# A change to a kernel

A Trainium2 kernel in raw Bass. Each change is traced through the code before it is run; then its result is given, and at the end why.

## The inputs

From the reference program:

~~~python
D_MODEL = 2048
BATCH = 1
SEQ = 256
DEPTH = 1
PLE_DIM = 256
R_HEADS = 16
R_HEAD = 64
R_WIDTH = R_HEADS * R_HEAD
DECAY_LORA = 64
AAA_LORA = 64
GATE_LORA = 160
R_GN_EPS = 64e-5
RWKV_COLS = 3 * R_WIDTH + DECAY_LORA + AAA_LORA + GATE_LORA
M_HEADS = 8
M_QK = 64
M_V = 128
M_WIDTH = M_HEADS * M_V
CONV_K = 4
CHUNK = 128
M_NORM_EPS = 1e-6
MLSTM_COLS = 2 * M_HEADS * M_QK + 2 * M_WIDTH + 2 * M_HEADS
GATE_COLS = 2 * D_MODEL
IN_COLS = RWKV_COLS + MLSTM_COLS + GATE_COLS
N_GROUPS = 4
EXPERTS_PER_GROUP = 8
N_EXPERTS = N_GROUPS * EXPERTS_PER_GROUP
TOP_K = 2
D_EXPERT = 512
MOE_BLOCK = 128
LN_EPS = 1e-5
ALPHA = (2 * DEPTH) ** 0.25
BETA = (8 * DEPTH) ** -0.25
F32 = jnp.float32
DEPTH_2 = 2
CHUNK_2 = 64
N_LEFT_CHUNKS = 8
BAND = (N_LEFT_CHUNKS + 1) * CHUNK_2
A_HEADS = 16
A_HEAD_DIM = 64
A_WIDTH = A_HEADS * A_HEAD_DIM
MAX_REL = 128
N_REL = 2 * MAX_REL + 1
S5_WIDTH = D_MODEL // 2
S5_GROUP = 16
S5_GROUPS = S5_WIDTH // S5_GROUP
S5_STATE = 64
DT_MIN = 0.001
def setup_inputs(seed=0):
    out = dict(first_inputs(seed))
    for name, value in second_inputs(seed + 1).items():
        if name != "x":
            out[name + "_2"] = value
    return out
def setup_inputs(seed=0):
    import zlib
    import numpy as np
    out = dict(_drawn_inputs(seed))
    spreads = {}
    factors = {'w_w2': 8.0,
     'a0': 8.0,
     'w_a2': 3.093,
     'k_k': 8.0,
     'k_a': 8.0,
     'r_k': 4.726,
     'lnx_w': 8.0,
     'lnx_b': 8.0,
     'conv_b': 8.0,
     'i_bias': 55.023,
     'f_bias': 34.712,
     'mh_w': 8.0,
     'b_gate': 8.0,
     'ln1_b': 4.366,
     'b_rg': 8.0,
     'b_re': 8.0,
     'ln2_b': 4.585,
     'norm_even_g_2': 6.531,
     'rel_bias_2': 4.551,
     's5_lambda_re_2': 64.0,
     's5_lambda_im_2': 58.488,
     's5_log_dt_2': 61.32,
     's5_b_re_2': 64.0,
     's5_b_im_2': 64.0,
     's5_c_re_2': 64.0,
     's5_c_im_2': 64.0,
     'w_glu_2': 4.812,
     'b_glu_2': 64.0,
     'norm_odd_g_2': 2.888}
    for name, (base, spread) in spreads.items():
        noise = np.random.default_rng([zlib.crc32(name.encode()), seed]).standard_normal(out[name].shape)
        drawn = base * np.exp(spread * noise) if base else spread * noise
        out[name] = __import__('jax').numpy.asarray(drawn.astype(out[name].dtype))
    for name, factor in factors.items():
        out[name] = (out[name] * factor).astype(out[name].dtype)
    return out
~~~

## The kernel

This version passes the check below. Parts that the changes do not touch are left out, as marked.

~~~python
import math
from itertools import chain
from contextlib import ExitStack
import concourse.bass as bass
from concourse import mybir
F32 = mybir.dt.float32
F32R = mybir.dt.float32r
ALU = mybir.AluOpType
ACT = mybir.ActivationFunctionType
AX = mybir.AxisListType
CAP = 64
LORA = ("w_w2", "w_a2", "w_g2")
ROWS = ("w_if", "w_f")
# ... lines 14 to 148 left out
class Work(Engine):
# ... lines 150 to 155 left out
    def split_to(self, j):
        w = self.stream
        while self.split_n < min(j, len(w.known), self.limit):
# ... lines 159 to 165 left out
            src = w.slot(i, spec)
            hi, lo = w.views(i, spec)
            if self.name == "act":
                self.wait_ge(("landed", w.tag, i), before is not None and ("used", w.tag, before) or None)
                self.activation(hi, src, ACT.Copy, event=("hi", w.tag, i))
            else:
                self.wait_ge(("hi", w.tag, i), before is not None and ("used", w.tag, before) or None)
                self.tt(lo, src, hi.bitcast(F32), ALU.subtract, event=("halved", w.tag, i))
    def more(self, n):
        self.split_to(self.split_n + n)
# ... lines 176 to 254 left out
def build(nc, I, out, plan=None, last=False):
    with ExitStack() as ctx:
# ... lines 257 to 295 left out
        xT = [blocks[:, :, h, :] for h in range(2)]
# ... lines 297 to 302 left out
        PB, QB, RB, BB = tm(1024), tm(1024), tm(1024), tm(1024)
# ... lines 304 to 330 left out
        sig_, aa, kk, Y, G = A1, A2, A3, A1, A2
# ... lines 332 to 342 left out
        rw = alloc(8 * 256).rearrange("p (k t) -> p k t", t=256)
# ... lines 344 to 350 left out
        colz = alloc(48).rearrange("p (b k h) -> p b k h", b=2, k=3)
# ... lines 352 to 378 left out
        x1T = xT
# ... lines 380 to 409 left out
        hT_ = xT
# ... lines 411 to 414 left out
        yT = uT
# ... lines 416 to 452 left out
        oTo = [fm_r(4) for _ in range(2)]
        oTo += [[at(markh + 2048 * i + 1024 * h, 1024, F32R).rearrange("p (k t) -> p k t", t=256) for h in range(2)]
                for i in range(2)]
        oTk = [[oTo[k // 4][h][:, k % 4, :] for k in range(16)] for h in range(2)]
        fr = at(invm_at, 768).rearrange("p (k t) -> p k t", t=256)
        bf = cols[:, 3:4]
        scso = [alloc(1536) for _ in range(2)]
        pro = alloc(1536).rearrange("p (j t) -> p j t", j=12)
        mxso = [alloc(32).rearrange("p (k b h) -> p k b h", k=4, b=2) for _ in range(2)]
        forget = [alloc(1536).rearrange("p (h x) -> p h x", h=4) for _ in range(2)]
        f_rows = nc.dram_tensor("f_rows", (16, 256), F32, kind="Internal").ap()
        F = [fr[0:16, k, :] for k in range(3)]
        rwt, hn = at(markh + 4096, 2048), at(markh + 8192, 4096).rearrange("p (b c) -> p b c", b=2)
        beside = {"colz": 6, "s0": 6, "num0": 2, "kt": 1, "c": 1, "s1": 1, "num1": 3, "in": 2, "br": 10}
        def hd(v):
            return v.rearrange("p b (h n) -> p b h n", n=64)
        def two(v, n):
            return v.unsqueeze(1).broadcast_to([128, 2, n])
        def half(v):
            return v.rearrange("p (b n) -> p b n", b=2)
        def hsel(j):
            return 2 * (j % 4) + j // 4
        ACROSS = (0, 4, 1, 5, 2, 6, 3, 7)
        def token_part(z, c, plain=False):
            if plain:
                return z[:, :, 512 * c:512 * c + 512].rearrange("p b (q j) -> p b j q", j=16)
            return z.rearrange("p b (j q) -> p b j q", j=16)[:, :, :, 32 * c:32 * c + 32]
        def tensor_program(e):
            pe = Tensor(e, counts, ring, stream, ident)
            def turn_columns(key, src, j, *after, of=(0, 1, 2, 3)):
                v = pe.take(key, j, of=of).rearrange("p (b k t) -> p b k t", b=2, k=4)
                pe.wait_ge(*after)
                for b in range(2):
                    for k in range(4):
                        pe.tr(v[:, b, k, :], src[:, b, 512 * j + 128 * k:512 * j + 128 * k + 128],
                              event=(key, j) if b == 1 and k == 3 else None)
            def turn_into(key, src, C, *after):
                for j in range(C // 512):
                    turn_columns(key, src, j, *after)
            def pieces_a(p, key, xt, KT, wn, c0, ncols, *after, bias=None, ex=None, of=(0, 1, 2, 3), halves="dve",
                         start=()):
                split = isinstance(xt, list)
                for ci, c in enumerate(range(0, ncols, 512)):
                    n = min(512, ncols - c)
                    v = half(p.take(key, ci, of=of))[:, :, 0:n]
                    p.wait_ge(*after)
                    if bias is not None:
                        for b in range(2):
                            p.mm(v[:, b, :], ones[0:1, 0:128], bias[0:1, c:c + n], True, False)
                    steps = start if start and ci == 0 else [(g0, ()) for g0 in range(0, KT, 2)]
                    for i, (g0, ready) in enumerate(steps):
                        p.wait_ge(*ready)
                        j, hi, lo_ = p.piece(wn, ex, 128 * g0, 2, c0 + c, n, halved=split and halves)
                        for b in range(2):
                            tb = slice(128 * b, 128 * b + 128)
                            for k in range(2):
                                st, sp = bias is None and i + k == 0, i == KT // 2 - 1 and k == 1
                                done = ("used", p.stream.tag, j) if b == 1 and k == 1 else None
                                if split:
                                    xh, xl = [z[g0 + k][:, tb] if isinstance(z, list) else z[:, g0 + k, tb] for z in xt]
                                    p.mm(v[:, b, :], xh, hi[:, k, :], st, False)
                                    p.mm(v[:, b, :], xh, lo_[:, k, :], False, False)
                                    p.mm(v[:, b, :], xl, hi[:, k, :], False, sp, event=done)
                                else:
                                    p.mm(v[:, b, :], xt[:, g0 + k, tb], hi[:, k, :], st, sp, event=done)
                        if i == KT // 2 - 1:
                            p.names((key, ci))
                        yield
            def pieces_b(key, xt, KT, wn, c0, ncols, *after, first=0, of=(0, 1, 2, 3), halves="dve"):
                split = isinstance(xt, list)
                for ci in range(first, first + ncols // 512):
                    c = c0 + 512 * ci
                    v = pe.take(key, ci, of=of).rearrange("p (m t) -> p m t", m=4)
                    pe.wait_ge(*after)
                    for g0 in range(0, KT, 2):
                        j, hi, lo_ = pe.piece(wn, None, 128 * g0, 2, c, 512, halved=split and halves)
                        for m in range(4):
                            cm = slice(128 * m, 128 * m + 128)
                            for k in range(2):
                                st, sp = g0 + k == 0 and m % 2 == 0, g0 + k == KT - 1
                                done = ("used", "s", j) if m == 3 and k == 1 else None
                                if split:
                                    xh, xl = xt[0][:, g0 + k, :], xt[1][:, g0 + k, :]
                                    pe.mm(v[:, m, :], hi[:, k, cm], xh, st, False)
                                    pe.mm(v[:, m, :], hi[:, k, cm], xl, False, False)
                                    pe.mm(v[:, m, :], lo_[:, k, cm], xh, False, sp, event=done)
                                else:
                                    pe.mm(v[:, m, :], hi[:, k, cm], xt[:, g0 + k, :], st, sp, event=done)
                        if g0 == KT - 2:
                            pe.names((key, ci))
                        yield
# ... lines 544 to 546 left out
            def proj_b(*args, **kw):
                for _ in pieces_b(*args, **kw):
                    pass
            def some(work, n):
                for _ in range(n):
                    next(work, None)
            def lora(key, wname, parts, *after, of=(0, 1, 2, 3)):
# ... lines 554 to 559 left out
                for c in range(2):
                    v = half(pe.take(key, c, of=of))
                    pe.wait_ge(("ur.loraT",), *after)
# ... lines 563 to 569 left out
            def rows_of(key, wn, xt, n, halves, *after, of=(0, 1, 2, 3)):
                ps = pe.take(key, of=of)
                pe.wait_ge(*after)
                j, hi, lo_ = pe.piece(wn, None, 0, 16, 0, n, halved=halves)
                o = ps[0:n, 0:256]
                for k in range(16):
                    pe.mm(o, hi[:, k, :], xt[0][:, k, :], k == 0, False)
                    pe.mm(o, hi[:, k, :], xt[1][:, k, :], False, False)
                    pe.mm(o, lo_[:, k, :], xt[0][:, k, :], False, k == 15, event=("used", "s", j) if k == 15 else None)
                pe.names((key,))
            def rwkv_inputs():
                two_of = (2, 3)
                def columns(ci):
                    n = min(512, 3360 - 512 * ci)
                    return pieces_a(pe, f"ur{ci}", xT, 16, "w_in", 512 * ci, n, of=(0, 1))
# ... lines 585 to 590 left out
                pe.wait_ge(("ur.gates",))
# ... lines 592 to 622 left out
            def rwkv():
                rest = chain(pieces_b("ml.qk", xT, 16, "w_in", 3360, 1024, of=(0,)),
                             pieces_a(pe, "ml.v", xT, 16, "w_in", 4384, 1024, of=(0,)),
                             pieces_a(pe, "ml.o", xT, 16, "w_in", 5424, 1024, of=(0,)))
                some(rest, 5)
                for b in range(2):
                    for hg in range(2):
                        rwkv_half(b, hg, rest)
            def rwkv_half(b, hg, rest):
# ... lines 632 to 639 left out
                def grid(key, lf, rf, *after):
                    v = take(*key, of=(1,)).rearrange("p (h t) -> p h t", h=8)
                    pe.wait_ge(*after)
# ... lines 643 to 659 left out
                for two_ in range(2):
                    ps = take(*K("rw.fm", two_))
                    pe.wait_ge(("rw.scaled",))
                    for j in range(8):
                        src = (RB, BB, QB, PB)[2 * two_ + j // 4]
                        pe.tr(ps[:, 128 * j:128 * j + 128],
                              src[:, b, 512 * hg + 128 * (j % 4):512 * hg + 128 * (j % 4) + 128],
                              event=K("rw.fm", two_) if j == 7 else None)
                some(rest, 2)
# ... lines 669 to 681 left out
                some(rest, 1)
# ... lines 683 to 690 left out
                some(rest, 1)
                for l in range(1, 6):
# ... lines 693 to 715 left out
                    if l < 5:
                        some(rest, 1)
# ... lines 718 to 727 left out
                    for d in range(2):
                        pd = slice(64 * d, 64 * d + 64)
                        pe.mm(ps[pd, 64 * j:64 * j + 64], XT[pd, j, :], nmv8[pd, j, :], True, True,
                              event=K("rw.u1") if j == 7 and d else None)
                for j in range(8):
                    pe.mm(ps[0:64, 512 + 64 * j:576 + 64 * j], L21[last, j, :], XT[last, j, :], True, True,
                          event=K("rw.xl") if j == 7 else None)
                some(rest, 1)
                ps = take(*K("rw.u2"))
                pe.wait_ge(K("rw.u1c"), K("rw.xlc"))
                for j in range(8):
                    pe.mm(ps[64:128, 64 * j:64 * j + 64], LT[first, j, :], nu8[first, j, :], True, True,
                          event=K("rw.u2") if j == 7 else None)
                some(rest, 1)
                ps = take(*K("rw.y"))
                pe.wait_ge(K("rw.uc"), K("rw.r1c"), K("rw.r2c"))
                if b == 1:
                    states_into(ps, row(rT))
                for q in range(4):
                    for a_ in range(2):
                        o = ps[:, 512 * a_ + 64 * q:512 * a_ + 64 * q + 64]
                        pe.mm(o, R1[:, 4 * a_ + q, :], vh[:, head(a_, q), :], b == 0, False)
                        pe.mm(o, R2[:, 4 * a_ + q, :], nu8[:, 4 * a_ + q, :], False, True,
                              event=K("rw.y") if a_ and q == 3 else None)
                if b == 0:
                    ps = take(*K("rw.z"))
                    kh, bh = [z[:, 0, :].rearrange("p (h n) -> p h n", n=64) for z in (QB, BB)]
                    for q in range(4):
                        o = [ps[64 * a_:64 * a_ + 64, 512 * a_ + 64 * q:512 * a_ + 64 * q + 64] for a_ in range(2)]
                        for a_ in range(2):
                            pe.mm(o[a_], kh[:, head(a_, q), :], vh[:, head(a_, q), :], True, False)
                        for a_ in range(2):
# ... lines 760 to 767 stand in the diff
                    v = take("ml.e", b).rearrange("p (h t) -> p h t", h=8)
                    pe.wait_ge(("ml.rr", 1), ("ml.sel",))
                    for j in range(8):
                        pe.mm(v[:, j, :], selm[0:8, hsel(j), :], R[6][:, 128 * b:128 * b + 128], True, True,
                              event=("ml.e", b) if j == 7 else None)
                def scores(b):
                    tb = slice(128 * b, 128 * b + 128)
                    v = take("ml.s", b).rearrange("p (h t) -> p h t", h=8)
                    pe.wait_ge(("ml.qs",))
                    for j in ACROSS:
                        pa, q = slice(64 * (j // 4), 64 * (j // 4) + 64), j % 4
                        pe.mm(v[:, j, :], qs[1][pa, q, tb], qs[0][pa, q, tb], True, True,
                              event=("ml.s", b) if j == 7 else None)
                def sums(b):
                    v, ps2 = take("ml.num", b).rearrange("p (h n) -> p h n", h=8), take("ml.den", b)
                    pe.wait_ge(("ml.ec", b), ("ml.v.c", 1))
                    for j in range(8):
                        h = hsel(j)
# ... lines 786 to 792 stand in the diff
                    for k in range(3):
                        pe.tr(ps[:, 24 * b + 8 * k:24 * b + 8 * k + 8], rr[0:8, b, k, :],
                              event=("ml.colz",) if b + k == 3 else None)
                maxima(0)
                some(rest, beside["s0"])
                scores(0)
                some(rest, beside["num0"])
                sums(0)
                some(rest, beside["kt"])
                ps = take("ml.kt")
                for q in range(4):
                    pe.tr(ps[:, 128 * q:128 * q + 128], qs[1][:, q, 0:128], event=("ml.kt",) if q == 3 else None)
                some(rest, beside["c"])
                ps, ps2 = take("ml.c"), take("ml.c2")
                pe.wait_ge(("ml.kg",))
                for j in ACROSS:
                    h = hsel(j)
                    pa, q = slice(64 * (j // 4), 64 * (j // 4) + 64), j % 4
                    pe.mm(ps[pa, 512 * (j // 4) + 128 * q:512 * (j // 4) + 128 * q + 128],
                          kg[:, 64 * h:64 * h + 64], vhm[:, 0, h, :], True, True)
                for j in ACROSS:
                    h = hsel(j)
                    pa, q = slice(64 * (j // 4), 64 * (j // 4) + 64), j % 4
                    pe.mm(ps2[pa, 512 * (j // 4) + q:512 * (j // 4) + q + 1], kg[:, 64 * h:64 * h + 64],
                          ones[:, 0:1], True, True, event=("ml.c",) if j == 7 else None)
                some(rest, beside["s1"])
                maxima(1)
                scores(1)
                some(rest, beside["num1"])
                sums(1)
                some(rest, beside["in"])
                ps, ps2 = take("ml.in"), take("ml.in2")
                pe.wait_ge(("ml.cst",))
# ... lines 826 to 832 left out
                some(rest, beside["br"])
# ... lines 834 to 951 left out
            def beyond():
                p = Tensor(e, counts, rest_ring, rest_stream, ident)
                p.stage("rest")
# ... lines 955 to 1010 left out
            def even():
# ... lines 1012 to 1038 left out
                rest = chain(queries(),
# ... lines 1040 to 1043 left out
                             native_b("s5.glu", yT, "w_glu_2", 0, 1024, (0, 1)))
# ... lines 1045 to 1071 left out
                for j in range(8):
                    some(rest, 2)
# ... lines 1074 to 1077 left out
                    some(rest, 4)
                    if j < 7:
                        b_times_u(j + 1)
                    some(rest, 2)
                some(rest, 1)
                y_of(7)
                some(rest, 1)
# ... lines 1085 to 1099 left out
                some(rest, 1)
                for u in range(4):
                    if u < 3:
                        scores(u + 1)
                        if u == 2:
                            pe.wait_ge(("s5.yT",))
                        some(rest, 7 if u else 4)
# ... lines 1107 to 1109 left out
                    some(rest if u < 3 else out, 1)
# ... lines 1111 to 1121 left out
            def odd():
                queries = pieces_b("od.q", hT_, 16, "w_in_odd_2", 0, 2048, of=(0, 1))
# ... lines 1124 to 1133 left out
                rows_of("od.f", "w_f", hT_, 16, "dve", of=(2, 3))
# ... lines 1135 to 1144 left out
                            pe.mm(o[:, 0:128], qTo[:, h, 0:128], kTo[:, h, 0:128], True, True)
                            pe.mm(o[:, 128:384], qTo[:, h, 128:256], kTo[:, h, :], True, True,
                                  event=("od.s", u, g2) if j else None)
                gates = pieces_b("od.z", hT_, 16, "w_in_odd_2", 6144, 2048, of=(0, 1))
                out = pieces_a(pe, "od.out", oTk, 16, "w_out_odd_2", 0, 2048, of=(0, 1),
                               start=[(2 * k, (("od.oT", k // 2),)) for k in range(8)])
                scores(0)
                some(gates, 2)
                for u in range(4):
                    if u < 3:
                        scores(u + 1)
                    some(gates, 6)
                    softmax_turn("od", u, scso[u % 2], of=(2, 3))
                    some(gates if u < 3 else out, 2)
                    for g2 in range(2):
                        ps = pe.take("od.o", u, g2, of=(2, 3))
                        pe.wait_ge(("od.pc", u, 1), ("od.v.c", 3))
                        for j in range(2):
                            m = 2 * g2 + j
                            h = 4 * u + m
                            o = ps[:, 512 * j:512 * j + 256]
                            pe.mm(o, vvo[:, 0, 128 * h:128 * h + 128],
                                  pro[:, 3 * m:3 * m + 2, :].rearrange("p a t -> p (a t)"), True, False)
                            pe.mm(o[:, 128:256], vvo[:, 1, 128 * h:128 * h + 128], pro[:, 3 * m + 2, :], False, True,
                                  event=("od.o", u, g2) if j else None)
                some(out, 30)
            pe.stage("in")
            first = pieces_a(pe, "ur6", xT, 16, "w_in", 3072, 288)
            for j, part in enumerate(((0,), (0, 1), (1, 2), (2, 3, 3))):
                turn_columns("in.xT", x, j, (f"landed.in{j}",), ("ident",))
                for i in part:
                    pe.wait_ge(("in.xTc", i))
                    some(first, 1)
            rwkv_inputs()
# ... lines 1179 to 1187 stand in the diff
            proj_b("mi.gm", xT, 16, "w_in", 8496, 2048)
            proj_b("mi.bm", ymT, 8, "w_bm", 0, 2048, ("ml.Tc", 1))
            outs = pieces_a(pe, "mi.o", xT, 16, "w_out", 0, 2048, of=(0, 1),
                            start=[(2 * k, (("mi.lo", k // 2),)) for k in range(8)])
            some(outs, 16)
            v = pe.take("pl.T", of=(2,)).rearrange("p (k b t) -> p k b t", k=4, b=2)
            pe.wait_ge(("landed.p",))
            for b in range(2):
                for k in range(2):
                    pe.tr(v[:, k, b, :], pt[:, b, 128 * k:128 * k + 128], event=("pl.T",) if b + k == 2 else None)
            some(outs, 16)
            pe.stage("moe")
            for c in range(2):
                proj_a(pe, f"pl.e{c}", pT, 2, "w_ple", 512 * c, 512, ("pl.Tc",), of=(2 + c,))
            gates = pieces_a(pe, "pl.g0", x1T, 16, "w_pg", 0, 512, of=(0, 1))
            other = (0, 1)
            for j, part in enumerate(((0,), (0, 1), (1, 2), (2, 3, 3))):
                turn_columns("l1.T", x, j, ("l1.x", j), of=other)
                if j:
                    other = (ring.made["l1.T", j][1],)
                for i in part:
                    pe.wait_ge(("l1.Tc", i))
                    some(gates, 1)
            logits_of(other)
            first_of = (ring.made["pl.g0", 0][1],)
            for c in range(1, 4):
                if c > 1:
                    proj_a(pe, f"pl.e{c}", pT, 2, "w_ple", 512 * c, 512, ("pl.Tc",), of=(c % 2 + 2,))
                gates = pieces_a(pe, f"pl.g{c}", x1T, 16, "w_pg", 512 * c, 512, of=other if c == 2 else first_of)
                some(gates, 2)
                if c == 1:
                    route(other)
                some(gates, 2)
# ... lines 1221 to 1224 left out
                some(gates, 4)
# ... lines 1226 to 1238 left out
        def vector_program(e):
# ... lines 1240 to 1246 left out
            def low_halves(key, hl, C, done):
                for j in range(C // 512):
                    v.ahead_of(key, j)
                    low_half(key, hl, j, done)
            def head_norm(y, tmp_, s, nh_, n, eps, key, *after):
                yh = y.rearrange("p b (h n) -> p b h n", n=n)
                th = tmp_.rearrange("p b (h n) -> p b h n", n=n)
                v.wait_ge(*after)
# ... lines 1255 to 1371 left out
            def rwkv_half(b, hg, ending):
# ... lines 1373 to 1443 left out
                for a_ in range(2):
                    yo = Y[:, b, 512 * hg:512 * hg + 512].rearrange("p (q a n) -> p q a n", q=4, a=2)[:, :, a_, :]
# ... lines 1446 to 1459 left out
                y = Y[:, b, 512 * hg:512 * hg + 512].rearrange("p (h n) -> p h n", n=64)
                y4 = Y[:, b, 512 * hg:512 * hg + 512].rearrange("p (a h n) -> p a h n", a=2, n=64)
                sq = UR[:, :, 3072:3328].rearrange("p a (h n) -> p a h n", n=64)
                s1, s2, s3, s4 = [sm[:, k, b, hs_] for k in range(4, 8)]
                def each(s):
                    return s.unsqueeze(2).broadcast_to([128, 8, 64])
                def split(s):
                    return s.rearrange("p (a h) -> p a h", a=2)
                v.red(s1, y, ALU.add)
                v.ts(s1, s1, 1.0 / 64, None, ALU.mult)
                v.tt(y, y, each(s1), ALU.subtract)
                v.tt(sq, y4, y4, ALU.mult)
                for a_ in range(2):
                    v.red(split(s2)[:, a_], sq[:, a_], ALU.add)
                v.ts(s2, s2, 1.0 / 64, 64e-5, ALU.mult, ALU.add, event=("rw.var", b, hg))
                def end():
                    vb = v_[:, b, 512 * hg:512 * hg + 512].rearrange("p (a h n) -> p a h n", a=2, n=64)
                    cs = slice(512 * hg, 512 * hg + 512)
                    v.wait_ge(("rw.std", b, hg))
                    v.rcp(s4, s3)
                    v.tt(y, y, each(s4), ALU.mult)
                    v.tt(sq, vb, split(sm[:, 3, b, hs_]).unsqueeze(3).broadcast_to([128, 2, 4, 64]), ALU.mult)
                    v.wait_ge(("landed.ln", b, hg))
                    v.tt(Y[:, b, cs], Y[:, b, cs], lnx[:, 0, :], ALU.mult)
                    v.tt(Y[:, b, cs], Y[:, b, cs], lnx[:, 1, :], ALU.add, event=("rw.normed", b, hg))
                    v.tt(y4, y4, sq, ALU.add)
                    v.tt(Y[:, b, cs], Y[:, b, cs], G[:, b, cs], ALU.mult, event=("rw.out",) if b + hg == 2 else None)
                return end
            def gate_rows():
                ps = v.bank("ml.if")
                v.wait_ge(("ml.if",), ("landed.if",))
                v.ts(R[0], ps[0:8, 0:256], gb[0:8, 0:1], None, ALU.add)
                v.ts(R[1], ps[32:40, 0:256], gb[32:40, 1:2], None, ALU.add)
                v.free("ml.if")
                v.stt(R[2], R[1], -1.0, R[1], ALU.mult, ALU.max, event=("ml.abs",))
            def mlstm():
                v.more(1)
                v.wait_ge(("ml.ln",))
                v.stt(R[3], R[1], 0.0, R[2], ALU.min, ALU.subtract)
                v.mset(R[7], 1.0)
                for b in range(2):
                    tb = slice(128 * b, 128 * b + 128)
                    v.scan(R[4][:, tb], R[7][:, tb], R[3][:, tb], 0.0, ALU.mult, ALU.add)
                    v.tt(R[5][:, tb], R[0][:, tb], R[4][:, tb], ALU.subtract)
                    if b == 0:
                        v.scan(R[6][:, tb], R[5][:, tb], R[5][:, tb], -3e38, ALU.max, ALU.max)
                        v.tt(gb[0:8, 2:3], R[4][:, 127:128], R[6][:, 127:128], ALU.add)
                        v.ts(gb[0:8, 3:4], R[6][:, 127:128], -1.0, None, ALU.mult)
                    else:
                        v.scan(R[6][:, tb], R[5][:, tb], R[5][:, tb], gb[0:8, 2:3], ALU.max, ALU.max)
                    v.copy(rr[0:8, b, 0, :], R[5][:, tb], scale=-1.0)
                    v.tt(rr[0:8, b, 1, :], R[4][:, tb], R[6][:, tb], ALU.add, event=("ml.am", b))
                v.more(1)
                v.wait_ge(("ml.tap",))
                for j in range(8):
                    for d in range(1, 4):
                        v.stt(qc[:, j, d:256], qk[j // 4][:, j % 4, 0:256 - d], cw[:, 3 - d, j:j + 1], qc[:, j, d:256],
# ... lines 1517 to 1523 stand in the diff
                        v.wait_ge(("ml.colz",))
                        v.copy(colz, ps[:, 0:48].rearrange("p (b k h) -> p b k h", b=2, k=3), event=("ml.cols",))
                        v.free("ml.colz")
                def decayed(b):
                    v.wait_ge(("ml.exp", b))
                    v.tt(E, E, tri_inc.unsqueeze(1).broadcast_to([128, 8, 128]), ALU.mult)
                def sums_of(b):
                    v.ahead_of("ml.s", b)
                    ps = v.bank("ml.s", b).rearrange("p (h t) -> p h t", h=8)
                    v.wait_ge(("ml.s", b))
                    v.tt(E, E, ps, ALU.mult, event=("ml.ec", b))
                    v.free("ml.s", b)
                    v.ahead_of("ml.num", b)
                    v.wait_ge(("ml.num", b))
                    v.copy(hh[:, b], v.bank("ml.num", b).rearrange("p (h n) -> p h n", h=8))
                    v.free("ml.num", b)
                    v.copy(sm2[:, 0, b, :], v.bank("ml.den", b)[:, 0:8])
                    v.free("ml.den", b)
                def over_sum(b):
                    v.stt(sm2[:, 1, b, :], sm2[:, 0, b, :], -1.0, sm2[:, 0, b, :], ALU.mult, ALU.max)
                    v.tt(sm2[:, 1, b, :], sm2[:, 1, b, :], colz[:, b, 1, :], ALU.max)
                    v.rcp(sm2[:, 2, b, :], sm2[:, 1, b, :])
                    v.tt(hh[:, b], hh[:, b], sm2[:, 2, b, :].unsqueeze(2).broadcast_to([128, 8, 128]), ALU.mult)
                decayed(0)
                v.wait_ge(("ml.silu", 0))
                v.tt(qs[0], qs[0], qc[:, 0:4, :], ALU.mult)
                v.wait_ge(("ml.silu", 1))
                v.stt(qs[1], qs[1], 0.125, qc[:, 4:8, :], ALU.mult, ALU.mult, event=("ml.qs",))
                sums_of(0)
                ps = v.bank("ml.kt")
                gz_ = colz[:, 0, 2, :].unsqueeze(2).broadcast_to([128, 8, 64])
                v.ahead_of("ml.kt")
# ... lines 1556 to 1576 left out
                for j in range(8):
                    h = hsel(j)
                    v.stt(hh[:, 1, h, :], ps[:, 128 * j:128 * j + 128], colz[:, 1, 2, h:h + 1], hh[:, 1, h, :],
                          ALU.mult, ALU.add)
                    o = 512 * (j // 4) + j % 4
                    v.stt(sm2[:, 0, 1, h:h + 1], ps2[:, o:o + 1], colz[:, 1, 2, h:h + 1],
# ... lines 1583 to 1677 left out
            def first_norm():
# ... lines 1679 to 1685 left out
                for j, (mid, end) in enumerate(((2, 2), (3, 4), (5, 6), (7, 8))):
# ... lines 1687 to 1692 left out
                    low_half("l1.T", xT, j, "l1.Tc")
# ... lines 1694 to 1840 left out
            def beyond():
                r = Vector(e, counts, rest_ring, rest_stream)
                r.stage("rest")
# ... lines 1844 to 1890 left out
            def even():
# ... lines 1892 to 1919 left out
                def gated(ci):
                    v.wait_ge(("s5.gate", ci))
                    v.tt(gt, gt, yT[:, 4 * ci:4 * ci + 4, :], ALU.mult)
# ... lines 1923 to 1940 left out
                v.wait_ge(("l2.rest", 1))
# ... lines 1942 to 2015 left out
            def s5():
                def gelu(j):
                    y1 = yT[:, j, :]
# ... lines 2019 to 2024 left out
                def gelu_end(j):
                    y1 = yT[:, j, :]
                    v.ts(y1, y1, 0.5, None, ALU.mult)
                    v.wait_ge(("s5.tanh", j))
                    v.stt(y1, gz, 1.0, y1, ALU.add, ALU.mult, event=("s5.yT",) if j == 7 else None)
# ... lines 2030 to 2123 left out
            for j in range(4):
                v.split_to(2 * j + 1 if j else 0)
                low_half("in.xT", xT, j, "in.xTc")
# ... lines 2127 to 2131 left out
            low_halves("rw.yT", yrT, 1024, "rw.yTc")
            v.stage("mlstm")
            mlstm()
            v.stage("mix")
            for c in range(4):
                m = mixT[:, 4 * c:4 * c + 4, :]
                v.ahead_of("mi.br", c)
                v.wait_ge(("mi.br", c), ("mi.gr.s", c))
                v.tt(m, m, v.bank("mi.br", c).rearrange("p (m t) -> p m t", m=4), ALU.mult)
                v.free("mi.br", c)
            low_halves("ml.T", ymT, 1024, "ml.Tc")
            for c in range(4):
                v.ahead_of("mi.gm", c)
            for c in range(4):
                m = mixT[:, 4 * c:4 * c + 4, :]
                v.ahead_of("mi.bm", c)
                v.wait_ge(("mi.bm", c), ("mi.gm.s", c))
                v.tt(gated[c], gated[c], v.bank("mi.bm", c).rearrange("p (m t) -> p m t", m=4), ALU.mult)
                v.free("mi.bm", c)
                v.tt(m, m, gated[c], ALU.add, event=("mi.mix", c))
                v.wait_ge(("mi.hi", c))
                v.tt(xT[1][:, 4 * c:4 * c + 4, :], m, xT[0][:, 4 * c:4 * c + 4, :].bitcast(F32), ALU.subtract,
                     event=("mi.lo", c))
            v.ahead_of("mi.o", 0)
            v.wait_ge(("landed.x2",))
            for ci in range(4):
                add_and_sum("mi.o", ci, ALPHA)
# ... lines 2159 to 2195 left out
            for ci in range(4):
                v.wait_ge(("l2.rest", 1))
# ... lines 2198 to 2221 left out
        def scalar_program(e):
            a = Scalar(e, counts, ring, stream)
            def high_half(key, hl, j, *after):
                ps = a.bank(key, j).rearrange("p (b k t) -> p b k t", b=2, k=4)
                dh = hl[0][:, 4 * j:4 * j + 4, :].rearrange("p k (b t) -> p b k t", b=2)
                a.wait_ge((key, j), *after)
                a.copy(dh, ps, event=(key + "h", j))
            def high_halves(key, hl, C, *after):
                for j in range(C // 512):
                    a.ahead_of(key, j)
                    high_half(key, hl, j, *after)
# ... lines 2233 to 2242 left out
            def rwkv_inputs():
# ... lines 2244 to 2253 left out
                a.activation(lo[:, :, 128:288], lo[:, :, 128:288], ACT.Sigmoid, event=("ur.gates",))
# ... lines 2255 to 2308 left out
                                ps = a.bank(*key)[:, 512 * a_:512 * a_ + 256].rearrange("p (h t) -> p h t", h=4)
                                a.ahead_of(*key, a_)
                                a.wait_ge((*key, a_))
                                a.copy((T1 if l else X)[:, 4 * a_:4 * a_ + 4, :], ps,
                                       event=("rw.t1c", b, hg, l, a_) if l else ("rw.x", b, hg, 0, a_))
                            a.free(*key)
                            if (b, hg, l) == (0, 1, 4):
                                out_of("ml.v", vm[:, :, 0:512], 0, event=("ml.v.c", 0))
                            if (b, hg, l) == (1, 0, 1):
                                out_of("ml.v", vm[:, :, 512:1024], 1, event=("ml.v.c", 1))
                        a.ahead_of("rw.xl", b, hg)
                        a.wait_ge(("rw.xl", b, hg))
                        a.copy(LT[0:64], a.bank("rw.u1", b, hg)[0:64, 512:1024].rearrange("p (h t) -> p h t", h=8),
                               event=("rw.xlc", b, hg))
                        if (b, hg) == (0, 0):
                            out_of("ml.qk", qk[1], 1, event=("ml.qk.c", 1), tokens=False)
                        if (b, hg) == (1, 1):
                            out_of("ml.o", om[1], 1, ACT.Sigmoid, event=("ml.oc", 1))
                norm_std(1, 1)
                a.ahead_of("ml.if")
            def norm_std(b, hg):
                hs_ = slice(8 * hg, 8 * hg + 8)
                std("rw", sm[:, 6, b, hs_], sm[:, 5, b, hs_], b, hg)
            def log_sigmoid(key, s, n):
                a.wait_ge((key + ".abs",))
                a.activation(s, s, ACT.Exp, scale=-1.0)
                a.activation(s, s, ACT.Ln, bias=ones[0:n, 0:1], event=(key + ".ln",))
            def mlstm():
                def gate(c):
                    for m in range(4):
                        if m == 0:
                            a.ahead_of("mi.gr", c)
                            a.wait_ge(("mi.gr", c))
# ... lines 2342 to 2348 stand in the diff
                    a.activation(qc[:, j, :], qk[j // 4][:, j % 4, :], ACT.Identity, bias=cw[:, 4, j:j + 1],
                                 scale=cw[:, 3, j:j + 1], event=("ml.tap",))
                    if j == 3:
                        a.more(1)
                a.wait_ge(("ml.am", 0))
                a.activation(rr[0:8, 0, 1, :], rr[0:8, 0, 1, :], ACT.Exp, scale=-1.0)
                a.activation(rr[0:8, 0, 2, :], R[5][:, 0:128], ACT.Exp, bias=gb[0:8, 3:4])
                a.wait_ge(("ml.am", 1))
                a.activation(rr[0:8, 1, 1, :], rr[0:8, 1, 1, :], ACT.Exp, scale=-1.0)
                a.activation(rr[0:8, 1, 2, :], R[6][:, 128:256], ACT.Exp, scale=-1.0, bias=gb[0:8, 2:3], event=("ml.rr", 1))
                def decays(b):
                    ps = a.bank("ml.e", b).rearrange("p (h t) -> p h t", h=8)
                    a.ahead_of("ml.e", b)
                    a.wait_ge(("ml.cols",), ("ml.e", b))
                    if b:
                        a.wait_ge(("ml.num", 0))
                    for j in range(8):
                        a.activation(E[:, j, :], ps[:, j, :], ACT.Relu, bias=colz[:, b, 0, hsel(j):hsel(j) + 1])
                    a.free("ml.e", b)
                    a.activation(E, E, ACT.Exp, scale=-1.0, event=("ml.exp", b))
                decays(0)
                a.more(1)
                a.wait_ge(("ml.conv", 0))
                a.activation(qs[0], qc[:, 0:4, :], ACT.Sigmoid, event=("ml.silu", 0))
                gate(0)
                a.ahead_of("ml.s", 0)
                a.wait_ge(("ml.conv", 1))
                a.activation(qs[1], qc[:, 4:8, :], ACT.Sigmoid, event=("ml.silu", 1))
                a.ahead_of("ml.num", 0)
                decays(1)
                gate(1)
                a.ahead_of("ml.in")
                gate(2)
                a.ahead_of("mi.gr", 3)
# ... lines 2383 to 2451 left out
            def beyond():
                r = Scalar(e, counts, rest_ring, rest_stream)
                r.stage("rest")
# ... lines 2455 to 2472 left out
            def even():
# ... lines 2474 to 2501 left out
                def high(u, o, *after):
                    a.wait_ge(*after)
# ... lines 2504 to 2521 left out
                a.wait_ge(("ev.scored", 3), ("l2.rest", 1))
# ... lines 2523 to 2568 left out
                    a.activation(zTo[u % 2], a.bank("od.z", u).rearrange("p (m t) -> p m t", m=4), ACT.Sigmoid,
                                 event=("od.zs", u))
                    if u == 3:
                        a.more(1)
                    turned_p("od", u, pro)
                    a.more(1)
                    a.wait_ge(("od.gated", u, 1))
                    a.copy(oTo[u][0], zTo[u % 2], event=("od.oTh", u))
            a.stage("in")
            for j in range(4):
                a.split_to(2 * j + 2 if j else 0)
                high_half("in.xT", xT, j)
            rwkv_inputs()
            a.stage("rwkv")
            rwkv()
            high_halves("rw.yT", yrT, 1024)
            a.stage("mlstm")
            mlstm()
            a.stage("mix")
            for c in range(4):
                a.ahead_of("mi.br", c)
            high_halves("ml.T", ymT, 1024)
            for c in range(4):
                for m in range(4):
                    if m == 0:
                        a.ahead_of("mi.gm", c)
                        a.wait_ge(("mi.gm", c))
                    a.activation(gated[c][:, m, :], a.bank("mi.gm", c)[:, 256 * m:256 * m + 256], ACT.Sigmoid,
                                 bias=bg[:, 16 + 4 * c + m:17 + 4 * c + m], event=("mi.gm.s", c) if m == 3 else None)
                a.free("mi.gm", c)
            for c in range(4):
                a.ahead_of("mi.bm", c)
                a.wait_ge(("mi.mix", c))
# ... lines 2602 to 2608 stand in the diff
            first = stream.first("w_pg")
            a.split_to(first + 2)
            a.activation(lst[:, 63:64], ones[:, 0:1], ACT.Sqrt)
            std("l1", lst[:, 54:56], lst[:, 52:54])
            for j, end in enumerate((3, 4, 6, 8)):
                a.split_to(first + end)
                high_half("l1.T", xT, j)
            for c in range(4):
                a.copy(token_part(xm[0], c), token_part(x, c, True), event=("mo.xmh", c))
                if c:
                    a.wait_ge(("pl.mul", c - 1))
                out_of(f"pl.g{c}", gsp, 0, ACT.Sigmoid, event=("pl.gate", c))
                if c == 0:
                    chosen()
            moe()
            a.limit = stream.first("w_out_even_2")
            with e.If(crowded[0] > 0):
                a.wait_ge(("mo.end", "dve"), ("mo.end", "pe"))
                beyond()
                a.wait_ge(("re.end", "pe"), ("re.end", "dve"))
            a.had = {}
            a.stage("even")
            a.activation(lst[:, 63:64], ones[:, 0:1], ACT.Sqrt)
            a.meet(7)
            std("l2", lst[:, 54:56], lst[:, 52:54])
            for j in range(4):
                ps = a.bank("ev.T", j).rearrange("p (k b t) -> p k b t", b=2, k=4)
                a.wait_ge(("ev.T", j))
                for k in (2, 3, 0, 1):
                    i = 4 * j + k
                    if k == 0:
                        a.wait_ge(("ev.hT", i + 1))
                    a.activation(squares[j][:, k, :].rearrange("p (b t) -> p b t", b=2), ps[:, k], ACT.Square,
# ... lines 2642 to 2667 left out
        def pool_program(e):
# ... lines 2669 to 2727 left out
            g.stage("mlstm")
# ... lines 2729 to 2731 left out
            g.wait_ge(("mi.lo", 3))
# ... lines 2733 to 2784 left out
            def make_phases(j, *after):
# ... lines 2786 to 2789 left out
                g.wait_ge(*after)
# ... lines 2791 to 2798 left out
            for h in range(2):
# ... lines 2800 to 2802 left out
                for b in range(2):
                    g.tt(x[:, b, ch], x[:, b, ch], l2w, ALU.mult)
                    g.tt(x[:, b, ch], x[:, b, ch], l2b, ALU.add, event=("l2.rest", h) if b else None)
                g.wait_ge(("l2.rest", h))
# ... lines 2807 to 2823 left out
        def sync_program(e):
# ... lines 2825 to 2844 left out
            def quarter(i):
# ... lines 2846 to 2855 left out
                else:
                    s.wait_ge(("mi.lo", 3))
# ... lines 2858 to 2909 left out
_PLAIN = ["x", "p", "w_in", "mu_shift", "w_w2", "w_a2", "w_g2", "k_k", "k_a", "r_k", "lnx_w", "lnx_b",
# ... lines 2911 to 2913 left out
def kernel(**inputs):
# ... lines 2915 to 2942 left out
    for k, n, c in (("w_if", "w_in", 5408), ("w_f", "w_in_odd_2", 8192)):
# ... lines 2944 to 2946 left out
    for c in range(2):
        rows[:, :, 32 * c:32 * c + 8] = a["w_if"].reshape(128, 16, 16)[:, :, 8 * c:8 * c + 8]
    a["w_if"] = rows.reshape(128, 640)
# ... lines 2950 to 2961 left out
~~~

## The check

Each version is built for the chip and then run in the instruction-level simulator with its race detector on. The run must end, and the outputs must be finite and agree with the reference within bounds. A version can fail by a data race, a semaphore race, a deadlock, NaN or inf, wrong values, a read of memory that it has not written, or a refusal by the build. The simulator fills memory that was never written with NaN and refuses most reads of bytes that still belong to an earlier tile.

## Change 1, to the kernel above

~~~diff
--- before.py
+++ after.py
@@ -760,8 +760,7 @@
                             pe.mm(o[a_], bh[:, head(a_, q), :], nu8[:, 4 * a_ + q, :], False, True,
                                   event=K("rw.z") if a_ and q == 3 else None)
                 some(rest, 1)
-            def mlstm():
-                rest = pieces_b("mi.gr", xT, 16, "w_in", 6448, 2048, of=(0, 1))
+            def mlstm(rest):
                 def take(*key):
                     return pe.take(*key, of=(2, 3))
                 def maxima(b):
@@ -786,7 +785,7 @@
                         pe.mm(v[:, h, :], E[:, j, :], vhm[:, b, h, :], True, True)
                         pe.mm(ps2[:, h:h + 1], E[:, j, :], ones[:, 0:1], True, True,
                               event=("ml.num", b) if j == 7 else None)
-                some(rest, beside["colz"])
+                some(rest, beside["colz"] - 1)
                 ps = take("ml.colz")
                 pe.wait_ge(("ml.rr", 1))
                 for b in range(2):
@@ -1179,9 +1178,11 @@
             pe.stage("rwkv")
             rwkv()
             rows_of("ml.if", "w_if", xT, 40, "pool")
+            gates = pieces_b("mi.gr", xT, 16, "w_in", 6448, 2048, of=(0, 1))
+            some(gates, 1)
             turn_into("rw.yT", Y, 1024, ("rw.out",))
             pe.stage("mlstm")
-            mlstm()
+            mlstm(gates)
             pe.stage("mix")
             proj_b("mi.br", yrT, 8, "w_br", 0, 2048)
             turn_into("ml.T", hm, 1024, ("ml.y",))
@@ -1517,7 +1518,8 @@
                               ALU.mult, ALU.add)
                     if j % 4 == 3:
                         v.names(("ml.conv", j // 4))
-                    v.more(1)
+                    if j:
+                        v.more(1)
                     if j == 3:
                         ps = v.bank("ml.colz")
                         v.ahead_of("ml.colz")
@@ -2342,7 +2344,7 @@
                         a.activation(mixT[:, 4 * c + m, :], a.bank("mi.gr", c)[:, 256 * m:256 * m + 256], ACT.Sigmoid,
                                      bias=bg[:, 4 * c + m:4 * c + m + 1], event=("mi.gr.s", c) if m == 3 else None)
                     a.free("mi.gr", c)
-                a.more(1)
+                a.more(2)
                 log_sigmoid("ml", R[2], 8)
                 a.wait_ge(("landed.if",))
                 for j in range(8):
@@ -2602,7 +2604,7 @@
                 a.copy(xT[0][:, 4 * c:4 * c + 4, :], mixT[:, 4 * c:4 * c + 4, :], event=("mi.hi", c))
             for ci in range(4):
                 a.ahead_of("mi.o", ci)
-                if ci == 0:
+                if ci == 1:
                     a.wait_ge(("landed.route",))
                     a.copy(wrh, wr, event=("mo.wrh",))
             a.stage("moe")
~~~

### Trace

1. Hunks in order.
   - PE `mlstm` now receives `rest` instead of creating `pieces_b("mi.gr", ...)`.
   - PE issues `beside["colz"] - 1` = 5 pieces before `ml.colz`, instead of 6.
   - The PE main line creates `gates` for `mi.gr` and issues one piece after `rows_of("ml.if")`, ahead of `turn_into("rw.yT", ...)`. This touches a PSUM slot of (0, 1), one stream piece, and the hi and lo halves.
   - The DVE conv loop skips `v.more(1)` at j = 0.
   - ACT `a.more(1)` before `log_sigmoid` becomes `a.more(2)`.
   - ACT copies `wr` to `wrh` at ci = 1 instead of ci = 0.

2. PE piece count. `pieces_b` yields once per `g0`, so a chunk of KT = 16 is 8 pieces and the 2048 columns are 32. Before, `some(rest, 6)` issued mi.gr pieces 0 to 5 ahead of colz. After, piece 0 is issued early and `some(rest, 5)` issues 1 to 5. Later calls continue the same generator with the same arguments. Trips at the ends: piece 0 has g0 = 0 with `st` true for m = 0 and 2, and piece 7 emits `pe.names(("mi.gr", 0))`. The total over `beside` is 6+6+2+1+1+1+3+2+10 = 32, which is now 31 inside `mlstm` plus 1 outside. No piece is lost or repeated.

3. Does the early piece read anything not ready? Its operands are `xT[0]`, `xT[1]` and the w_in columns from 6448. The preceding `rows_of("ml.if", "w_if", xT, ...)` on the same queue reads both xT halves already, and every input projection did so earlier. The printed writer that overwrites xT is `mi.hi`/`mi.lo` in the mix stage, far later, and it follows `mi.mix`, which depends on mi.bm. The operands hold.

4. Can the transposes of `rw.yT` land in the open accumulation of `mi.gr` 0? `pe.take(... of=(0,1))` holds one of four slots of 1024 fp32, which is two banks of 2 KiB each. `turn_columns` then takes two slots of (0,1,2,3). The body of `take` is left out. The input stage gives evidence: it takes in.xT 0, the long-lived `ur6`, then in.xT 1, 2 and 3, all over (0,1,2,3), while `ur6` accumulates until its eighth piece. Those three later takes must avoid `ur6`, since its bank is released only after completion. A choice that takes the oldest slot fits this. Here only two takes follow `mi.gr` 0 before the restricted `of=(2, 3)` takes, so two slots other than mi.gr's and ml.if's are available. Were a taken slot still occupied, PE would wait for its free; the printed lines do not suggest such a choice.

5. Accumulation flags. By the Trainium skill's PSUM page, a start flag clears written bits only in its own bank and quadrants. The transposes use a different two-bank slot, so piece 1 of mi.gr still adds onto piece 0. `first_mm` at m = 0 and m = 2 covers the two banks, and m = 1 and 3 find clear bits. The long hold across the transposes is harmless to the sum.

6. Does the mi.gr slot become free without a later PE instruction? Slots 0 and 1 were last used by `ml.o` (freed around the ACT `out_of` of (1,1)) or by rwkv tiles. Their consumers precede `rw.yT` in the ACT and DVE programs and wait for already issued PE work. mi.gr 0 is released by ACT `gate(0)`; the next chunk of the same key takes from (0,1) and need not reuse that slot at once. No cycle appears.

7. Halves for piece 0. PE needs hi from ACT and lo from DVE before it reaches `rw.yT`. ACT `high_halves` calls `a.ahead_of("rw.yT", 0)` before waiting for the transpose, and DVE `low_halves` calls `v.ahead_of(key, j)` before `low_half`. Their body is unseen, but each use places the splits PE consumes before that key, and the plan is indexed by key. Both engines therefore supply piece 0 first. ACT does not need `rw.yT` to make hi 0, and the data of `rw.out` do not depend on piece 0. This closes.

8. DVE count by hand. After: lo 0, 1 and 2 before rw.yT; `v.more(1)` at `mlstm` start gives lo 3; `v.more(1)` after `ml.am` gives lo 4; conv j = 0 gives none; j = 1, 2, 3 give lo 5, 6, 7. Then `v.ahead_of("ml.colz")` needs pieces 0 to 7, already made. Before: lo 0, 1, 2 and 3, then four at j = 0 to 3, also eight. The skipped call balances the early one exactly.

9. ACT count by hand. After: hi 0, 1 and 2 before rw.yT; `a.more(2)` gives hi 3, 4; j == 3 of the tap loop gives hi 5; `a.ahead_of("ml.e", 0)` gives hi 6, 7. DVE lo 3 and lo 4 need hi 3 and hi 4, both ahead of every ACT wait on `ml.am`. DVE lo 6 at conv j = 2 needs hi 6. ACT reaches hi 6 after waits on `ml.am` 0 and 1, which DVE posted before the conv loop, and does it before `a.wait_ge(("ml.cols",), ...)`. ACT never waits there for `ml.conv`. No loop closes.

10. Could the extra hi split block on a slot? A split waits for `("used", tag, before)`. Suppose as few as two slots: hi 2 would need piece 0 used. PE issues piece 0 before rw.yT, and lo 0 is already made, so it completes. hi 3 would need piece 1, whose lo 1 is made by DVE before its `ml.ln` wait. Larger rings wait for older pieces. The extra early split has no dependence on `log_sigmoid`, so `ml.ln` cannot be trapped behind it.

11. Moved `wrh` copy. At ci = 1 the ACT queue first runs `ahead_of("mi.o", 0)` and `ahead_of("mi.o", 1)`. Those depend on PE use of mi.o pieces and on DVE `add_and_sum`, not visibly on `wrh`. The copy still waits for `landed.route`, keeps the event `mo.wrh`, and runs once in `range(4)`. One reader is the logits work after the outs. A reader placed between the DVE sums would be in left-out lines; nothing printed shows one. A later write into `wrh` cannot overtake its previous contents' readers any more than the earlier one did.

12. Build-side checks: no new shape, dtype or allocation is introduced. `rest` becomes a parameter, and its sole call passes `gates`. The later local `gates = pieces_a(...)` rebinds only after `some(rest, beside["br"])` consumed the last piece. This closes too.

13. Weighing: PE issues 6 pieces before colz, and the counts of halves agree at 8 on DVE and ACT. The riskiest new access is the open `mi.gr` 0 slot beside the two `rw.yT` takes, closed by the key-based `ahead_of("rw.yT", ...)` calls and by the slot choice already exercised with `ur6`. The remaining uncertainty is the unseen `take` and the unseen readers of `wrh`. The forecast is that the version ends with the same values.

Verdict before the run: it passes the check (chance of passing: 82 in 100).

### Result

The version passed the check. It also gave the right result on a Trainium2 chip.

## Why change 1 passed

A near version deadlocked:

~~~text
DeadlockException: Deadlock detected!
simulate(): machine quiescent with 40 timeline(s) still parked — deadlock:
  core 0 I-30067: parked on SemWait { wait: SyncWait { sync_type: semaphore, id: 143, ant_name: Some("act_mlstm"), wait_mode: sem_ge_imm, wait_value: Some(29), wait_reg: None }, receive_overhead_ns: 11 }
  core 0 I-38593: parked on SemWait { wait: SyncWait { sync_type: semaphore, id: 116, ant_name: Some("dve_mlstm"), wait_mode: sem_ge_imm, wait_value: Some(33), wait_reg: None }, receive_overhead_ns: 4 }
[cut]
~~~

From that version to this one:

~~~diff
--- before.py
+++ after.py
@@ -487,7 +487,7 @@
                         pe.tr(v[:, b, k, :], src[:, b, 512 * j + 128 * k:512 * j + 128 * k + 128],
                               event=(key, j) if b == 1 and k == 3 else None)
-            def turn_into(key, src, C, *after, of=(0, 1, 2, 3)):
+            def turn_into(key, src, C, *after):
                 for j in range(C // 512):
-                    turn_columns(key, src, j, *after, of=of)
+                    turn_columns(key, src, j, *after)
             def pieces_a(p, key, xt, KT, wn, c0, ncols, *after, bias=None, ex=None, of=(0, 1, 2, 3), halves="dve",
                          start=()):
@@ -1178,8 +1178,8 @@
             pe.stage("rwkv")
             rwkv()
-            rows_of("ml.if", "w_if", xT, 40, "pool", of=(2, 3))
+            rows_of("ml.if", "w_if", xT, 40, "pool")
             gates = pieces_b("mi.gr", xT, 16, "w_in", 6448, 2048, of=(0, 1))
             some(gates, 1)
-            turn_into("rw.yT", Y, 1024, ("rw.out",), of=(2, 3))
+            turn_into("rw.yT", Y, 1024, ("rw.out",))
             pe.stage("mlstm")
             mlstm(gates)
@@ -1495,5 +1495,5 @@
                 v.stt(R[2], R[1], -1.0, R[1], ALU.mult, ALU.max, event=("ml.abs",))
             def mlstm():
-                v.more(2)
+                v.more(1)
                 v.wait_ge(("ml.ln",))
                 v.stt(R[3], R[1], 0.0, R[2], ALU.min, ALU.subtract)
@@ -2605,5 +2605,5 @@
             for ci in range(4):
                 a.ahead_of("mi.o", ci)
-                if ci == 2:
+                if ci == 1:
                     a.wait_ge(("landed.route",))
                     a.copy(wrh, wr, event=("mo.wrh",))
~~~

The tight place is the count of low halves that DVE makes before it posts `("ml.cols",)`. ACT makes hi 0, 1 and 2 before it waits for `rw.yT`, then hi 3 and 4 (`a.more(2)`), hi 5 at `if j == 3`, and hi 6 and 7 in `a.ahead_of("ml.e", b)`. It then waits for `("ml.cols",)`, and hi 8 comes only from the `a.more(1)` after `decays(0)`. DVE may therefore make at most lo 7 before that event. It makes lo 0, 1 and 2 before rw.yT, lo 3 and 4 by the two `v.more(1)` calls, and lo 5, 6, 7 at j = 1, 2, 3 under `if j:`.

The near version had `v.more(2)`, which moves the j = 3 split to lo 8. Counting one increment per instruction, hi 8 is the 29th of `act_mlstm`: 2 + 2 + 8 + 1 + 4 + 2 + 8 + 1 + 1. The `ml.cols` copy is then the 33rd of `dve_mlstm`: 2 + 2 + 7 + 5 + 1 + 12 + 3 + 1. Both match the message's wait values. The roles are likely DVE on 29 and ACT on 33, since the message names no engine for either instruction. The rule, from the code, is that `lo` waits for `hi`, and each queue runs in order.

The trace in hindsight. The forecast was right. Steps 8 and 9 decided it: eight low halves before `ml.colz`, with hi 6 and 7 made before the `ml.cols` wait. Recounted with what `ahead_of` adds, both hold. Step 9 names the `ml.cols` wait but does not say that hi 8 lies behind it, so the margin of zero is not shown; step 13 ranks the open PSUM slot as riskiest instead.

Steps 4, 6, 7, 10 and 11 rest on left-out bodies of `take`, `ahead_of`, the stream ring and the readers of `wrh`. Step 6 also leaves out that `ml.if` may take slot 0 or 1. The pass settles these doubts for this version only as to outcome. The slot restriction or the later `wrh` copy alone is not run.

To carry over. When split calls are moved between two in-order queues, count for each cross-engine event the last low half made before it and the last high half that the other engine makes before waiting for it.
